# A change to a kernel

A Trainium2 kernel in Tile. Each change is traced through the code before it is run; then its result is given, and at the end why.

## The inputs

From the reference program:

~~~python
D_MODEL = 2048
BATCH = 1
SEQ = 256
DEPTH = 1
GRID_W = 64
CTX_LEN = 256
NORM_EPS = 1e-6
RW_HEADS = 16
RW_HEAD_DIM = 64
RW_WIDTH = RW_HEADS * RW_HEAD_DIM
RW_DECAY_RANK = 96
RW_ICLR_RANK = 96
RW_GATE_RANK = 64
RW_GN_EPS = 64e-5
RW_COLS = 3 * RW_WIDTH + 2 * RW_DECAY_RANK + 2 * RW_ICLR_RANK + RW_GATE_RANK
RW_SPLITS = (RW_WIDTH, 2 * RW_WIDTH, 3 * RW_WIDTH, 3 * RW_WIDTH + 2 * RW_DECAY_RANK,
             3 * RW_WIDTH + 2 * RW_DECAY_RANK + 2 * RW_ICLR_RANK)
GDN_HEADS = 8
GDN_HEAD_DIM = 128
GDN_WIDTH = GDN_HEADS * GDN_HEAD_DIM
GDN_CONV = 5
GDN_CHUNK = 64
GDN_CONV_COLS = 3 * GDN_WIDTH
GDN_AB_COLS = 4 * GDN_HEADS
GATE_COLS = 2 * D_MODEL
IN_SPLITS = (RW_COLS, RW_COLS + GDN_CONV_COLS, RW_COLS + GDN_CONV_COLS + GDN_WIDTH,
             RW_COLS + GDN_CONV_COLS + GDN_WIDTH + GDN_AB_COLS)
N_IN = IN_SPLITS[-1] + GATE_COLS
FFN_HIDDEN = -(-8 * D_MODEL // (3 * 256)) * 256
kernel_name = 'hybrid_rwkv7_gdn_dit_block'
~~~

The reference program's inputs, by name, type and shape:

~~~text
x: float32 [1, 256, 2048]
c: float32 [1, 2048]
ctx: float32 [1, 256, 2048]
c_ctx: float32 [2048]
w_ada: float32 [1, 2048, 12288]
b_ada: float32 [1, 12288]
norm1_w: float32 [1, 2048]
w_in: float32 [1, 2048, 11744]
rw_mu: float32 [1, 3520]
rw_w0: float32 [1, 2, 1024]
rw_w2: float32 [1, 2, 96, 1024]
rw_a0: float32 [1, 2, 1024]
rw_a2: float32 [1, 2, 96, 1024]
rw_g2: float32 [1, 64, 1024]
rw_k_k: float32 [1, 1024]
rw_k_a: float32 [1, 1024]
rw_r_k: float32 [1, 16, 64]
rw_ln_w: float32 [1, 1024]
rw_ln_b: float32 [1, 1024]
gdn_conv_w: float32 [1, 5, 3072]
gdn_a_log: float32 [1, 2, 8]
gdn_dt_bias: float32 [1, 2, 8]
gdn_norm_w: float32 [1, 128]
merge_p_a: float32 [1, 1024, 2048]
merge_p_b: float32 [1, 1024, 2048]
w_out: float32 [1, 2048, 2048]
norm2_w: float32 [1, 2048]
ffn_w_gate_up: float32 [1, 2048, 11264]
ffn_w_down: float32 [1, 5632, 2048]
final_norm_w: float32 [2048]
~~~

## The kernel

This version passes the check below. Parts that the changes do not touch are left out, as marked.

~~~python
import itertools
from contextlib import ExitStack
import numpy as np
import concourse.bacc as bacc
import concourse.bass as bass
import concourse.tile as tile
from concourse import mybir
from concourse.bass_utils import run_bass_kernel_spmd
F32 = mybir.dt.float32
F32R = mybir.dt.float32r
AF = mybir.ActivationFunctionType
ALU = mybir.AluOpType
PSUM = bass.MemoryType.PSUM
DRAM = bass.MemoryType.DRAM
P = 128
D = 2048
KT = D // P
T = 256
HID = 5632
NH = HID // P
NPAIR = 8
NGH = 8
DECAY = 0.6065306597126334
GATES_A, GATES_B = (6, 2, 3, 3, 0, 1, 4, 3), (2, 2, 0, 1, 0, 2, 10, 1)
RANK = dict(cast=-94, lowrank=-64, prepare=59, grams=34, inverse=-56, values=6, scan=-39, begin=196, head_scan=145, head_inverse=100, head_grams=123, decays=137, tokens=77, features=120, gate_out=137, lowrank_out=105, row_tile=486)
LAT = dict(dma=2.04, hop=0.255, own=0.092, grp=32, cg=4, turn=0.17)
LNEXP = "natural_log_exp_and_others"
SIGM = "sigmoid_and_others"
UNIT = 64 * 64 + 64
_C = {}
# ... lines 31 to 36 left out
NC_COLS = _n
_P = {}
# ... lines 39 to 44 left out
NP_COLS = _n
def const_array():
    c = np.zeros((P, NC_COLS), np.float32)
    def put(name, a):
        lo, hi = _C[name]
        c[:, lo:hi] = np.asarray(a, np.float32).reshape(P, hi - lo)
# ... lines 51 to 58 left out
    same = (i % 16)[:, None] == np.arange(16)[None]
# ... lines 60 to 70 left out
class Places:
    def __init__(self, pool, arena, *tags):
        self.pool, self.slots, at = pool, {}, 0
        for tag, n, bufs in tags:
            self.slots[tag] = itertools.cycle([arena[:, at + n * i:at + n * i + n] for i in range(bufs)])
            at += n * bufs
    def tile(self, shape, dtype, tag=None, name=None, bufs=1):
        tag = tag or name
        if tag not in self.slots:
            return self.pool.tile(shape, dtype, tag=tag, name=name, bufs=bufs)
        t = next(self.slots[tag])[:, :int(np.prod(shape[1:]))]
        ax = "abcd"[:len(shape) - 1]
        return t.rearrange(f"p ({' '.join(ax)}) -> p {' '.join(ax)}", **dict(zip(ax, shape[1:])))
HOP = LAT['hop']
class Op:
    def __init__(self, lane, cost, call, kind=None):
        self.lane, self.cost, self.call, self.kind = lane, cost, call, kind
class Lane:
    def __init__(self, engine, fixed, each, own, psum=0.0):
        self.engine, self.fixed, self.each, self.own, self.psum = engine, fixed, each, own, psum
# ... lines 91 to 119 left out
def slow(op):
    op.cost += 1.3
    return op
def quad(ops):
    for o in ops:
        o.cost *= 0.5
    return ops
class Loads:
    def __init__(self, queue):
        self.queue, self.free = queue, 0.0
    def __call__(self, out, src, slow=1.0):
        self.queue.dma_start(out, src)
        cost = int(np.prod(out.shape)) * 4 / 360e3 * slow
        self.free = max(self.free, weave.now) + cost
        return self.free + LAT["dma"] - weave.now
class Banks:
    def __init__(self, pool, tag, n):
        self.pool, self.tag, self.free = pool, tag, [0.0] * n
    def tile(self):
        return self.pool.tile([P, 512], F32, tag=self.tag, name=self.tag)
class Weave:
    def __init__(self):
        self.work, self.free, self.done, self.now, self.kind = [], {}, {}, 0.0, "split"
    def add(self, rank, gen, at=None):
        now = self.now
        w = [rank, gen, None, now if at is None else at, None, None]
        self.work.append(w)
        self.step(w, None)
        self.now = now
# ... lines 149 to 163 left out
    def there(self, w):
        x = w[5]
        if isinstance(x, tuple) and isinstance(x[0], Banks):
            return len(x[0].free) >= len(x)
        return bool(x.free) if isinstance(x, Banks) else x in self.done
    def take(self, w):
        x = w[5]
        w[5] = None
        if isinstance(x, tuple) and isinstance(x[0], Banks):
            w[3] = max([w[3]] + [b.free.pop(0) for b in x])
            return [b.tile() for b in x]
        if isinstance(x, Banks):
            w[3] = max(w[3], x.free.pop(0))
            return x.tile()
        w[3] = max(w[3], self.done[x] + HOP)
    def ready(self, *name):
        self.done[name] = self.now
    def release(self, banks):
        banks.free.append(self.now)
# ... lines 183 to 223 left out
def emit(ctx: ExitStack, tc, A, out, dbg=None):
    nc = tc.nc
    V, S, G, Q = nc.vector, nc.scalar, nc.gpsimd, nc.sync
    E = nc.tensor
# ... lines 228 to 233 left out
    cst = ent(tc.tile_pool(name="cst", bufs=1))
    wp = ent(tc.tile_pool(name="wp", bufs=2))
    pmm = ent(tc.tile_pool(name="pmm", bufs=3, space=PSUM))
    pa = ent(tc.tile_pool(name="pa", bufs=2, space=PSUM))
    pi = ent(tc.tile_pool(name="pi", bufs=1, space=PSUM))
    psq = ent(tc.tile_pool(name="psq", bufs=2, space=PSUM))
    dpool = ent(tc.tile_pool(name="dpool", bufs=1, space=DRAM))
    C = cst.tile([P, NC_COLS], F32, name="C")
    Q.dma_start(C, A["consts"])
    PR = cst.tile([P, NP_COLS], F32, name="PR")
    Q.dma_start(PR, A["prm"])
    def c_(name):
        return C[:, _C[name][0]:_C[name][1]]
    def p_(name, i=None, rows=P):
        lo, hi = _P[name]
        if i is None:
            return PR[:rows, lo:hi]
        return PR[:rows, lo + i:lo + i + 1]
# ... lines 252 to 260 left out
    def pst(pool, tag, shape=None):
        return pool.tile([P, 512], F32, tag=tag, name=tag)
    mod = cst.tile([P, 96], F32, name="mod")
    NMU = 29
    om = cst.tile([P, NMU], F32, name="om")
    mq = cst.tile([P, NMU, 4], F32, name="mq")
    mc = cst.tile([P, NMU, 2], F32, name="mc")
# ... lines 268 to 273 left out
    omka = cst.tile([P, 8], F32, name="omka")
    V.tensor_scalar(omka, p_("ka"), -1.0, 1.0, ALU.mult, ALU.add)
    scanm = cst.tile([P, 512], mybir.dt.bfloat16, name="scanm")
    V.memset(scanm, 1.0)
    zero = cst.tile([P, 130], F32, name="zero")
# ... lines 279 to 282 left out
    def load_w(src, M, nk, kchunk=8, ks=0):
# ... lines 284 to 286 left out
        for k0, k1 in zip([ks] + ends, ends):
# ... lines 288 to 290 left out
            raw = wpool[-1].tile([P, 8, P], F32, tag="wraw", name="wraw", bufs=1) if len(wpool) > 1 and piece % 4 == 3 else \
                wp.tile([P, 8, P], F32, tag="wraw", name="wraw", bufs=3)
            hi, lo = (pool.tile([P, 8, P], F32R, tag=t, name=t, bufs=2) for t in ("whi", "wlo"))
# ... lines 294 to 301 left out
    def gemm(ps, wt, X, n, first=True, last=True):
        Xh, Xl = X
        for i, (k, hi, lo) in enumerate(wt):
            E.matmul(ps, hi, Xh[:, k, :n], start=first and i == 0, stop=False)
            E.matmul(ps, hi, Xl[:, k, :n], start=False, stop=False)
            E.matmul(ps, lo, Xh[:, k, :n], start=False, stop=last and i == len(wt) - 1)
    def split(hi, lo, src):
        S.copy(hi, src)
        V.tensor_sub(lo, src, hi.bitcast(F32))
    hx_ctx = ExitStack()
    hx = hx_ctx.enter_context(tc.tile_pool(name="hx", bufs=1, side="right"))
    H2 = (hx.tile([P, KT, 2, T], F32R, name="hxh"), hx.tile([P, KT, 2, T], F32R, name="hxl"))
    HX = tuple(t.rearrange("p k a t -> p k (a t)") for t in H2)
    def rms_scale(pool, parts, n, name, keep=False):
        ps = pst(pa, "pa")
        for i, sq in enumerate(parts):
            E.matmul(ps[:, :n], ones, sq, start=i == 0, stop=i == len(parts) - 1)
        r = pool.tile([P, n], F32, tag=name, name=name)
        S.activation(r, ps[:, :n], AF.Ln, bias=eps, scale=1.0 / D)
        if keep:
            two = pst(psq, "s")
            S.activation(two[:, :n], r, AF.Exp, scale=-0.5)
        S.activation(r, r, AF.Exp, scale=-0.5)
        return (two[:, :n], r) if keep else r
    def square_sum(pool, src, acc, first):
        sq = pool.tile([P, T], F32, tag="sq", name="sq", bufs=3)
        S.activation(acc if first else sq, src, AF.Square)
        return sq
    ck = cst.tile([P, KT, 2], F32, name="ck")
    Q.dma_start(ck, A["ck"])
    S.activation(ck, ck, AF.Silu)
    scr = [dpool.tile([2 * 8 * 2 * UNIT], F32, name=f"scr{i}") for i in range(2)]
    tscr = [dpool.tile([2 * 8 * 2 * UNIT], F32, name=f"tscr{i}") for i in range(2)]
    NE = 8
    with tc.tile_pool(name="p0", bufs=1) as p0, \
            tc.manual_schedule(engines={mybir.EngineType.PE, mybir.EngineType.DVE, mybir.EngineType.Activation,
                                        mybir.EngineType.SP}):
        modc = p0.tile([P, 32], F32, name="modc")
        xt = p0.tile([P, KT, T], F32, name="xt")
        ct = p0.tile([P, KT, T], F32, name="ct")
        ckr = p0.tile([P, KT, 2, 16], F32, name="ckr")
        low = [pst(pi, "pi"), pst(pmm, "mm"), pst(psq, "s"), pst(psq, "s"), pst(pmm, "mm"), pst(pa, "pa")]
        LOWS = ((0, P, 512), (P, P, 512), (2 * P, P, 512), (3 * P, 96, 512), (480, P, 512), (608, P, T))
        NL = 736
        aws, lws = {}, {}
        def load_ada(e, c):
            w = aws[e, c] = p0.tile([P, 4, 4, P], F32, tag="aw", name="aw", bufs=6)
            Q.dma_start(w, A["ada_first"][e, :, 4 * c:4 * c + 4])
        def load_low(e):
            lws[e] = [wp.tile([P, 8, P], F32, tag="wraw", name="wraw", bufs=3).rearrange("p k m -> p (k m)")[:, :NL]
                      for _ in range(2)]
            for k in range(2):
                Q.dma_start(lws[e][k], A["w_low"][e, :, k])
# ... lines 355 to 357 left out
        for c in range(4):
            load_ada(0, c)
        load_low(0)
        V.tensor_copy(ckr, ck.unsqueeze(3).to_broadcast([P, KT, 2, 16]))
        ps = pst(pa, "pa")
        for k in range(KT):
            sq = p0.tile([P, 2, T], F32, tag="sq", name="sq", bufs=4)
# ... lines 365 to 368 left out
        rs = p0.tile([P, 2, T], F32, name="rs")
        S.preload_act_table_set(LNEXP)
        V.tensor_copy(rs.rearrange("p a t -> p (a t)"), ps)
        ps = pst(pa, "pa")
# ... lines 373 to 375 left out
        s1 = p0.tile([P, 2, 16], F32, name="s1")
        def ada_part(ps, e, c):
            for i in range(4):
                k = 4 * c + i
                for g in range(4):
                    E.matmul(ps[32 * g:32 * g + 32, 0:P], ckr[:, k].rearrange("p a b -> p (a b)"), aws[e, c][:, i, g],
                             start=k == 0, stop=k == KT - 1)
        def rows_of(e, ps, between):
            rows = p0.tile([P, 2, T], F32, tag="sq", name="rows", bufs=4)[:, 0, 0:P]
# ... lines 385 to 387 left out
            for _ in between:
                pass
            pv = pt[:, 0:P].rearrange("p (a k i) -> p a k i", a=2, k=2)
            g = slice(2 * e, 2 * e + 2)
            for i, m in enumerate((mod, modc)):
                V.tensor_add(m[:, 0:32].rearrange("p (a k) -> p a k", a=2)[:, :, g], pv[:, :, :, 16 * i],
                             p_("bada")[:, 0:32].rearrange("p (a k) -> p a k", a=2)[:, :, g])
                V.scalar_tensor_tensor(s1[:, i, g], m[:, 16 + 2 * e:18 + 2 * e], 1.0, p_("n1")[:, g], ALU.add, ALU.mult)
            todo = [(src, i, k, m) for k in range(2 * e, 2 * e + 2) for i, (src, m) in enumerate(((xt, mod), (ct, modc)))]
            for src, i, k, m in todo:
                V.scalar_tensor_tensor(src[:, k, :], src[:, k, :], s1[:, i, k:k + 1], rs[:, i], ALU.mult, ALU.mult)
# ... lines 399 to 402 left out
        def low_split(e):
            res = []
            for k in range(2):
                pool = p0 if e % 2 else wp
                hi, lo = (pool.tile([P, 8, P] if pool is wp else [P, NL], F32R, tag=f"{t}{k}" if pool is p0 else t, name=t,
                                    bufs=1 if pool is p0 else 2) for t in ("whi", "wlo"))
                if pool is wp:
                    hi, lo = (t.rearrange("p k m -> p (k m)")[:, :NL] for t in (hi, lo))
                S.copy(hi, lws[e][k])
                V.tensor_sub(lo, lws[e][k], hi.bitcast(F32))
                res.append((hi, lo))
            return res
        def low_products(e, w):
            for ps, (o, m, n) in zip(low, LOWS):
                for k in range(2):
                    gemm(ps[:m, :n], [(2 * e + k, w[k][0][:, o:o + m], w[k][1][:, o:o + m])], HX, n,
                         e == 0 and k == 0, e == NE - 1 and k == 1)
                yield
        TILES = ((0, 0, 0, 0), (1, 1, 1, 1), (1, 1, 1, 1), (0, 2, 1, 1), (0, 1, 2, 1),
                 (0, 2, 1, 1), (0, 1, 2, 1), (0, 1, 1, 1), (0, 2, 1, 1))
        before = None
        for part in range(NE + 1):
            if part < NE:
                ps = pst(pmm, "mm")
            for c in range(4):
                if part + 1 < NE:
                    load_ada(part + 1, c)
                if part < NE:
                    ada_part(ps, part, c)
                if c == 0 and part < NE:
                    w = low_split(part)
                    if part + 1 < NE:
                        load_low(part + 1)
                for _ in itertools.islice(before or (), TILES[part][c]):
                    pass
            if part < NE:
                rows_of(part, ps, before or ())
                before = low_products(part, w)
            else:
                for _ in before:
# ... lines 443 to 445 left out
    def shift(ps, M, j, dst, ctx_part=True):
# ... lines 447 to 450 left out
        def add(o, i, sc):
            return v.scalar_tensor_tensor(o, i, sc, o, ALU.mult, ALU.add)
# ... lines 453 to 459 left out
    def blocks(t, n):
        a = t[0:16]
        return bass.AP(a.tensor, a.offset, [[1040, n], [64, 16], [1, 16]])
    def unit_rows(t, h, u0, nu):
        a = t[0:16]
        return bass.AP(a.tensor, a.offset + (2 * u0 + h) * UNIT, [[64, 64], [2 * UNIT, nu], [1, 64]])
    def invert(pool, Lt, parts, nu, which, full, fill):
        h2 = nu // 2
        late = 0.0 if nu == 16 else 1.2
        sl, tl = scr[which], tscr[which]
        T0 = pool.tile([P, nu, 64], F32, tag="iv0", name="T0")
        Tx = pool.tile([P, nu, 64], F32, tag="ivx", name="Tx", bufs=2)
        us = (slice(0, h2), slice(h2, nu))
        flip = T0[:, us[0]]
        for h in range(2):
# ... lines 475 to 480 left out
        yield w + late
        nb = nu * 8
        xt = pool.tile([P, 512], F32, tag="XT", name="XT")
        X, TT = (xt[:, i:i + 256].rearrange("p (a b) -> p a b", a=16) for i in (0, 256))
# ... lines 485 to 488 left out
        prod = pool.tile([P, 64], F32, tag="prod", name="prod")
# ... lines 490 to 496 left out
        for h in range(2):
            r = slice(64 * h, 64 * h + 64)
            dq(T0[r, us[0]], unit_rows(tl, h, 0, h2), 2)
            w = dq(Tx[r, us[1]], unit_rows(tl, h, h2, h2), 2)
        yield w + late
        yield v.transpose(Tx[:, us[0]], T0[:, us[0]])
        yield v.transpose(T0[:, us[1]], Tx[:, us[1]])
        def N_(h, u):
            return T0[64 * h:64 * h + 64, u, :]
        def Nt_(h, u):
            return Tx[64 * h:64 * h + 64, u, :]
        fours = [(h, u, 32 * b, slice(64 * h + 32 * b, 64 * h + 32 * b + 32)) for u in range(nu) for h in range(2) for b in range(2)]
        Qm = xt[:, :16 * nu].rearrange("p (u c) -> p u c", c=16)
        ps = yield pib
        pv = ps[:, 0:32 * nu].rearrange("p (k u c) -> p k u c", k=2, c=16)
        yield [e.matmul(pv[r, 0, u], Lt(h, u)[b:b + 32, b:b + 32], T0[r, u, b + 16 * (u // h2):b + 16 * (u // h2) + 16],
                        start=True, stop=True) for h, u, b, r in fours]
        for d in range(2):
            yield v.scalar_tensor_tensor(Qm[:, us[d]], pv[:, 0, us[d]], low16[:, d:d + 1],
                                         eye16[:, d].unsqueeze(1).to_broadcast([P, h2, 16]), ALU.mult, ALU.add)
        if nu == 16:
            yield [e.matmul(pv[64 * h:64 * h + 64, 1, u], Tx[64 * h:64 * h + 64, u, :], Qm[64 * h:64 * h + 64, u, :],
                            start=True, stop=True) for u in range(nu) for h in range(2)]
        else:
            yield [e.matmul(pv[r, 1, u], Tx[r, u, b:b + 32], Qm[r, u, :], start=True, stop=True) for h, u, b, r in fours]
        for h in range(2):
            yield [(s.copy if h else v.tensor_copy)(T0[r, us[d], b + 16 * d:b + 16 * d + 16], pv[r, 1, us[d]])
                   for d in range(2) for b in (0, 32) for r in (slice(64 * h + b, 64 * h + b + 32),)]
        weave.release(pib)
        yield v.transpose(Tx, T0)
        quads = []
        for i in range(h2):
# ... lines 529 to 533 left out
        def out(t, d, h, ps, low):
            rows = slice(64 * h + 32 * d, 64 * h + 32 * d + 32) if low else slice(64 * h + 32 - 32 * d, 64 * h + 64 - 32 * d)
            cols = slice(32 - 32 * d, 64 - 32 * d) if low else slice(32 * d, 32 * d + 32)
            return (s.copy if h else v.tensor_copy)(t[rows, us[d], cols],
                                                    ps[rows, 0:32 * h2].rearrange("p (i c) -> p i c", c=32))
        ps = yield pib
        yield [e.matmul(ps[dst, 32 * i:32 * i + 32], Lt(h, u)[cs, cd], T0[src, u, cs], start=True, stop=True)
               for i, h, u, src, dst, cs, cd in quads]
        qo = pool.tile([P, h2, 32], F32, tag="ivo", name="qo")
        yield v.tensor_copy(qo, ps[:, 0:32 * h2].rearrange("p (i c) -> p i c", c=32))
        if full:
            yield [e.matmul(ps[src, 32 * i:32 * i + 32], qo[dst, i, :], Tx[dst, u, cd], start=True, stop=True)
                   for i, h, u, src, dst, cs, cd in quads]
            for h in range(2):
                yield [out(Tx, d, h, ps, True) for d in range(2)]
            weave.release(pib)
            ps = yield pib
        yield [e.matmul(ps[dst, 32 * i:32 * i + 32], Tx[dst, u, cd], qo[dst, i, :], start=True, stop=True)
               for i, h, u, src, dst, cs, cd in quads]
        for h in range(2):
            yield [out(T0, d, h, ps, False) for d in range(2)]
        weave.release(pib)
        return N_, Nt_, Tx
    oad = dpool.tile([8, P, T], F32, name="oad")
    abd = dpool.tile([4, 32, P], F32, name="abd")
    gtok = cst.tile([P, 4, 16], F32, name="gtok")
    btok = cst.tile([P, 4, 16], F32, name="btok")
    gct = cst.tile([P, 4, 16], F32, name="gct")
    grow = dpool.tile([2, 16, 512], F32, name="grow")
    egc = cst.tile([P, 4, 16], F32, name="egc")
    eta = cst.tile([P, 4, 16], F32, name="eta")
    egl = cst.tile([P, 4, 16], F32, name="egl")
    sgd_ = dpool.tile([8, P, 4, 512], F32, name="sgd_")
    arp = ent(tc.tile_pool(name="arp", bufs=1))
    arena = arp.tile([P, 9544], F32, name="arena")
# ... lines 569 to 572 left out
    rs = rk_ctx.enter_context(tc.tile_pool(name="rs", bufs=1, reuse_waits="tile"))
    def c3(t):
        return t.rearrange("p (c t) -> p c t", t=64)
    rpool = rs
    rs = Places(rs, arena, *rplaces)
    half = (slice(0, 64), slice(64, 128))
    pr = [{} for _ in range(NPAIR)]
    def turn(src, g0, ng, put):
        ps = yield pab
        yield [e.transpose(ps[:, P * g:P * g + P], src[:, P * (g0 + g):P * (g0 + g) + P], ident) for g in range(ng)]
        for j in range(2):
            yield [put(j, i, ps[half[i], 0:P * ng].rearrange("p (g k) -> p g k", k=P)[:, :, 64 * j:64 * j + 64])
                   for i in range(2)]
        weave.release(pab)
# ... lines 587 to 589 left out
    sgd = rs.tile([64, T], F32, tag="sgd", name="sgd")
    def lowrank_out(p, j, ps, so):
        yield s.activation(so, ps, AF.Sigmoid, bias=p_("w0" if j < 2 else "a0", 8 * (j % 2) + p))
        weave.release(psb)
        yield s.dma_start(sgd_[p, :, j], so)
        yield 2.5
        if j == 3:
            weave.ready("lowrank", p)
    def lowrank():
        yield s.preload_act_table_set(SIGM)
        lin = rs.tile([P, 2, 8, 2, 64], F32, tag="KB", name="lin", bufs=2).rearrange("p a b c d -> p (a b c d)")[:96].rearrange("p (j t) -> p j t", j=4)
        raw = rs.tile([P, 4, 64], F32, tag="Y", name="raw").rearrange("p a b -> p (a b)")[:64]
        ab = rs.tile([P, 512], F32, tag="XT", name="ab")[:32]
        for j, b in ((0, pib), (2, psb), (1, mmb), (3, psb)):
            ps = low[j]
            yield from shift(ps, 96, 24 + j, lin[:, j])
            if j < 2:
                yield s.activation(lin[:, j], lin[:, j], AF.Tanh)
                yield s.copy(raw[32 * j:32 * j + 32], ps[96:P, 0:T])
            if j == 2:
                yield s.copy(ab, ps[96:P])
                Q.dma_start(abd.rearrange("b r t -> r b t"), ab.rearrange("r (b t) -> r b t", b=4))
            weave.release(b)
        out = [rs.tile([P, 8, 2, 64], F32, tag=f"VX{i}", name="lo").rearrange("p a b c -> p (a b c)") for i in range(2)]
        out = [t[:, n:n + 512] for t in out for n in (0, 512)]
        for p in range(NPAIR):
# ... lines 616 to 620 left out
            if p % 2 == 0:
                w = wp.tile([P, 8, P], F32, tag="wraw", name="wraw", bufs=3)
# ... lines 623 to 627 left out
    def prepare(p):
# ... lines 629 to 631 left out
        k = rs.tile([P, 512], F32, tag="k", name="k")
# ... lines 633 to 636 left out
        r = rs.tile([P, T], F32, tag="r", name="r")
# ... lines 638 to 643 left out
        kk = rs.tile([P, 512], F32, tag="kkn", name="kkn")
        yield s.activation(kk, k, AF.Square, scale=p_("kk", p))
        ps = yield pab
        yield e.matmul(ps, bd64, kk, start=True, stop=True)
        inv = rs.tile([P, 512], F32, tag="t1", name="inv")
        yield s.activation(inv, ps, AF.Ln, bias=eps)
        weave.release(pab)
        yield s.activation(inv, inv, AF.Exp, scale=-0.5)
        yield v.scalar_tensor_tensor(kk, k, p_("kk", p), inv, ALU.mult, ALU.mult)
        for d in range(2):
            if p:
                yield "grams", p - 1, d
            sg = rs.tile([P, 512], F32, tag="sg", name="sg")
            dq(sg, sgd_[p, :, d, :])
            ic = rs.tile([P, 512], F32, tag="ic", name="ic", bufs=2)
            yield dq(ic, sgd_[p, :, 2 + d, :])
            cs = sg
            ei = rs.tile([P, 8, 65], F32, tag="ei", name="ei")
# ... lines 662 to 665 left out
            else:
                G.memset(ei[:, :, 64:65], 1.0)
                inc, exc, end = ei[:, :, 0:64], ei[:, :, 1:65], ei[:, :, 0:1]
                yield v.tensor_tensor_scan(cs[:, ::-1], scanm, sg[:, ::-1], 0.0, ALU.mult, ALU.add)
            yield s.activation(inc, c3(cs), AF.Exp, scale=-DECAY)
            en = rs.tile([P, 512], F32, tag="t1", name="en")
            yield s.activation(en, cs, AF.Exp, scale=DECAY)
            if not d:
# ... lines 674 to 677 left out
                o["et"] = et = rs.tile([P, 16], F32, tag="et", name="et", bufs=3)
                o["LT"] = rs.tile([P, 2, 8, 64], F32, tag="LT", name="LT", bufs=2)
            yield v.tensor_copy(et[:, 8 * d:8 * d + 8].unsqueeze(2), end)
            la = o["la", d] = rs.tile([P, 4, 2, P], F32, tag=f"LAl{d}", name="LAl", bufs=3)
            lc = o["lc", d] = rs.tile([P, 4, 2, 64], F32, tag=f"LAc{d}", name="LAc", bufs=3)
            for j, h in enumerate(half):
                yield v.tensor_mul(la[h, :, j, 0:64], c3(kk)[h, 0:4, :], exc[h, 0:4, :])
                yield v.tensor_mul(la[h, :, j, 64:P], c3(r)[h], inc[h, 0:4, :])
                yield v.tensor_mul(lc[h, :, j, :], c3(kk)[h, 4:8, :], exc[h, 4:8, :])
            kd = rs.tile([P, 512], F32, tag=f"kd{d}", name="kd")
            yield v.tensor_scalar(kd, ic, p_("ka", p), omka[:, p:p + 1], ALU.mult, ALU.add)
            yield v.tensor_mul(kd, kd, k)
            if d == 0:
                if p > 2:
                    yield "out", p - 3
                o["kb"] = kb = rs.tile([P, T], F32, tag="bon", name="bon", bufs=3)
# ... lines 694 to 705 left out
    def grams(p, d):
# ... lines 707 to 709 left out
        def m4(a, b, rows):
            return rmask[rows, d, a:b].unsqueeze(1).to_broadcast([64 if rows != slice(0, P) else P, 4, b - a])
        p1, p2 = yield pab, pab
        yield quad([e.matmul(ps[h if src is ic else half[1 - j], 64 * c:64 * c + 64], src[h, T + 64 * c:T + 64 * c + 64],
                             lc[h, c, j, :], start=True, stop=True)
                    for c in range(4) for ps, src in ((p1, ic), (p2, kt)) for j, h in enumerate(half)])
        yield v.tensor_mul(LT[:, d, 4:8, :], c3(p1[:, 0:T]), m4(0, 64, slice(0, P)))
        weave.release(pab)
        for j in range(2):
            h = half[1 - j]
            yield v.tensor_mul(lc[h, :, j, :], c3(p2[h, 0:T]), m4(0, 64, h))
        weave.release(pab)
        p1, p2 = yield pab, pab
        yield quad([e.matmul(ps[h if src is ic else half[1 - j], P * c:P * c + P], src[h, 64 * c:64 * c + 64], la[h, c, j, :],
                             start=True, stop=True) for c in range(4) for ps, src in ((p1, ic), (p2, kt)) for j, h in enumerate(half)])
        pv = p1.rearrange("p (c t) -> p c t", t=P)
        yield v.tensor_mul(LT[:, d, 0:4, :], pv[:, :, 0:64], m4(0, 64, slice(0, P)))
        weave.ready("LT", p, d)
        pw = p2.rearrange("p (c t) -> p c t", t=P)
        for j in range(2):
            h = half[1 - j]
            yield v.tensor_mul(la[h, :, j, :], pw[h], m4(0, P, h))
        weave.release(pab)
        if d == 0:
            o["Pm"] = rs.tile([P, 2, 4, 64], F32, tag="Pm", name="Pm", bufs=3)
        yield v.tensor_mul(o["Pm"][:, d], pv[:, :, 64:P], m4(64, P, slice(0, P)))
        weave.release(pab)
        if d == 0:
            if p > 1:
                yield "scan", p - 2
            o["KB"] = rs.tile([P, 2, 8, 2, 64], F32, tag="KB", name="KB", bufs=2)
        else:
            yield "grams", p, 0
        KB = o["KB"]
        yield from turn(ic, 0, 4, lambda j, i, w: s.copy(KB[half[j], d, i::2, j, :], w))
        yield from turn(kt, 0, 4, lambda j, i, w: s.copy(KB[half[1 - j], d, i::2, j, :], w))
        weave.ready("grams", p, d)
    def inverse(p):
# ... lines 748 to 752 left out
        LT = o["LT"]
        N, _, _ = yield from invert(rs, lambda h, u: LT[64 * h:64 * h + 64, u // 8, u % 8, :],
                                    lambda h, d: [(0, LT[64 * h:64 * h + 64, d])], 16, p % 2, False, g)
        for d in range(2):
            yield "grams", p, d
        KB, Pm = o["KB"], o["Pm"]
        p0, p1 = yield pab, pab
        pm = yield pib
        ops = []
        pairs = [(d, c) for d in range(2) for c in range(8)]
        for i, (d, c) in enumerate(pairs):
            ops += [e.matmul((p0, p1)[d][half[1 - j], 64 * c:64 * c + 64], N(j, 8 * d + c), KB[half[j], d, c, j, :],
                             start=True, stop=True) for j in range(2)]
            if i % 2:
                dm, m = divmod(i // 2, 4)
                ops += [e.matmul(pm[half[j], T * dm + 64 * m:T * dm + 64 * m + 64], N(j, 8 * dm + m), Pm[half[j], dm, m, :],
                                 start=True, stop=True) for j in range(2)]
        yield quad(ops)
        for d, ps in enumerate((p0, p1)):
            yield [s.copy(KB[half[j], d, :, j, :], c3(ps[half[1 - j]])) for j in range(2)]
            weave.release(pab)
        yield v.tensor_copy(Pm.rearrange("p d c k -> p (d c k)"), pm)
        weave.release(pib)
        weave.ready("inverse", p)
    def values(p):
        o = pr[p]
        yield "vgemm", p
        o["v"] = val = rs.tile([P, 512], F32, tag="v", name="v")
# ... lines 781 to 784 left out
        ps = yield pab
# ... lines 786 to 789 left out
    def scan(p):
# ... lines 791 to 794 left out
        VX = []
        for i, g0 in enumerate((2, 0)):
            vx = rs.tile([P, 8, 2, 64], F32, tag=f"VX{i}", name="VX")
            yield from turn(o["v"], g0, 2, lambda j, i, w: s.copy(
                vx.rearrange("p (d c) s k -> p d c s k", d=2)[half[1 - j], :, i::2, j, :],
                w.unsqueeze(1).to_broadcast([64, 2, 2, 64])))
            VX.append(vx)
        weave.ready("turned", p)
        yield "inverse", p
        for d in range(2):
            yield "grams", p, d
        LAl, LAc, KB, Pm, et = [o["la", d] for d in range(2)], [o["lc", d] for d in range(2)], o["KB"], o["Pm"], o["et"]
        Y = rs.tile([P, 4, 64], F32, tag="Y", name="Y")
        for n in range(8):
# ... lines 809 to 812 left out
            both = slice(m, 8 - m, 7 - 2 * m)
            dh = [(d, j, h) for d in range(2) for j, h in enumerate(half)]
            ps = yield psb
            ops = []
            for d, j, h in dh:
                w = slice(0, P) if n else half[1 - j]
                ops.append(e.matmul(ps[h, 64 * d:64 * d + 64], la[d][w, cm[d], j, 0:64], vx[w, 4 * d + cm[d], j, :],
                                    start=True, stop=True))
            yield ops
            acc = yield psb
            ops = []
            if 0 < n < 7:
                for d, j, h in dh:
                    ops.append(e.matmul(acc[h, 64 * d:64 * d + 64], ident[:, h], vx[:, 4 * d + cm[d], j, :],
                                        start=d == 0, stop=False))
            if n >= 4:
                for d, j, h in dh:
                    ops.append(e.matmul(acc[h, P + 64 * d:P + 64 * d + 64], vx[:, 4 * d + cm[d], j, :],
                                        la[d][:, cm[d], j, 64:P], start=n == 7 and d == 0, stop=False))
            if ops:
                yield ops
            for j, h in enumerate(half):
                yield s.copy(vx[h, both, j, :], c3(ps[h, 0:P]))
            weave.release(psb)
            ops = []
            if n < 7:
                for d, j, h in dh:
                    ops.append(e.matmul(acc[h, 64 * d:64 * d + 64], KB[:, d, cs_[d], j, :], vx[:, 4 * d + cm[d], j, :],
                                        start=n == 0 and d == 0, stop=n < 4 and d == 1))
            if n >= 4:
                for d, j, h in dh:
                    ops.append(e.matmul(acc[h, P + 64 * d:P + 64 * d + 64], vx[h, 4 * d + cm[d], j, :], Pm[h, d, cm[d], :],
                                        start=False, stop=d == 1))
            yield ops
            if n < 7:
                c0 = cs_[0]
                end = et[:, c0:9 + cs_[1]:8 + cs_[1] - c0].unsqueeze(2)
                i = (n + 1) % 4
                vx = VX[0] if n < 3 else VX[1]
                for j, h in enumerate(half):
                    yield v.tensor_mul(vx[h, i:8 - i:7 - 2 * i, j, :], c3(acc[h, 0:P]), end[h].to_broadcast([64, 2, 64]))
            if n >= 4:
                y = Y[:, m:4 - m:3 - 2 * m] if m < 2 else Y[:, m::3 - 2 * m] if m == 3 else Y[:, 2:0:-1]
                if n < 6:
                    yield v.tensor_copy(y, c3(acc[:, P:2 * P]))
                else:
                    yield v.tensor_add(y, c3(acc[:, P:2 * P]), y)
            weave.release(psb)
        weave.ready("scan", p)
        Yf = Y.rearrange("p c t -> p (c t)")
        g2 = rs.tile([P, P], F32, tag="gate", name="g2")[:64]
        Q.dma_start(g2, A["g2"][:, P * p:P * p + P])
        ps = yield pab
        yield e.matmul(ps[:, T:], g2, sgd, start=True, stop=True)
        gate = rs.tile([P, T], F32, tag="y3", name="gate")
# ... lines 868 to 870 left out
        y2 = rs.tile([P, T], F32, tag="y2", name="y2")
# ... lines 872 to 875 left out
        yield s.activation(y2, y2, AF.Exp, scale=-0.5)
# ... lines 877 to 884 left out
    gts_ = dpool.tile([40, P, T], F32, name="gts_")
    gate_next = iter(range(40))
    def gate_out(pool, j, ps):
        g = pool.tile([P, T], F32, tag="gt", name="gt")
        yield s.copy(g, ps[:, :T])
        weave.release(mmb)
        Q.dma_start(gts_[j], g)
    def cast(src, i):
        raws = []
        for c in range(2):
            raw = wp.tile([P, 8, P], F32, tag="wraw", name="wraw", bufs=3)
            raws.append((raw, weave.now + dq(raw, src[:, 8 * c:8 * c + 8, :])))
        for c, (raw, at) in enumerate(raws):
# ... lines 898 to 900 left out
            hi, lo = (wp.tile([P, 8, P], F32R, tag=t, name=t) for t in ("whi", "wlo"))
# ... lines 902 to 922 left out
        def choose():
            for i, (what, p, need) in enumerate(todo):
                if need is None or weave.done.get(need, 1e9) <= weave.now:
                    return todo.pop(i)[:2]
        def source(what, p):
            return A["w128"][48 + p if what == "g" else 3 * p + "kvr".index(what) if what in "kvr" else 24 + 3 * p + "KVQ".index(what)]
# ... lines 929 to 968 left out
    class Shared:
        def __init__(self):
            self.arena = Places(None, arena, *gplaces)
        def tile(self, shape, dtype, tag=None, name=None, bufs=1):
            tag = tag or name
            if tag not in shared:
                return self.arena.tile(shape, dtype, tag=tag, name=name)
            own, n, bufs = shared[tag]
            t = rpool.tile(first[own], F32, tag=own, name=name, bufs=bufs)
            if len(first[own]) > 2:
                ax = "abcd"[:len(first[own]) - 1]
                t = t.rearrange(f"p {' '.join(ax)} -> p ({' '.join(ax)})")
            ax = "abcd"[:len(shape) - 1]
            t = t[:, :int(np.prod(shape[1:]))]
            return t.rearrange(f"p ({' '.join(ax)}) -> p {' '.join(ax)}", **dict(zip(ax, shape[1:])))
    gs = Shared()
    hd = [{} for _ in range(NGH)]
    nbtok = cst.tile([P, 4, 16], F32, name="nbtok")
    al = cst.tile([P, 1], F32, name="al")
    ob = gs.tile([P, 8, T], F32, name="ob")
    gorder = ([2, 3, 0, 1], [3, 2, 1, 0])
    TF = []
    def begin():
# ... lines 992 to 994 left out
        l2s = gs.tile([P, 512], F32, tag="l2s", name="sc")
        sp, bet, t0, t1 = (l2s[:, i:i + P] for i in range(0, 512, P))
        t2 = gs.tile([P, 512], F32, tag="row", name="t2")[:, 0:P]
        yield dq(sp, abd.rearrange("b r t -> (b r) t"))
        yield s.activation(bet, sp, AF.Sigmoid)
        yield s.activation(sp, sp, AF.Identity, bias=p_("dtb"))
        yield s.preload_act_table_set(LNEXP)
        yield s.activation(t0, sp, AF.Abs)
        yield s.activation(t0, t0, AF.Exp, scale=-1.0)
# ... lines 1004 to 1020 left out
        ps = yield pab
        yield [e.transpose(ps[:, P * i:P * i + P], t, ident) for i, t in enumerate((sp, bet, t0, t1))]
        pv = ps.rearrange("p (a b c) -> p a b c", a=4, b=4)
# ... lines 1024 to 1042 left out
        for i in range(2):
            tf = gs.tile([P, 8, P], F32, name=f"TF{i}")
# ... lines 1045 to 1050 left out
        pv = ps[:, 0:T * n].rearrange("p (s t) -> p s t", s=n)
# ... lines 1052 to 1060 left out
    def l2n(t, n, scale=1.0):
        sq = gs.tile([P, 512], F32, tag="l2s", name="l2s")
        yield s.activation(sq[:, :n], t[:, :n], AF.Square)
        ps = yield pab
        yield e.matmul(ps[:, :n], ones, sq[:, :n], start=True, stop=True)
        yield s.activation(sq[:, :n], ps[:, :n], AF.Ln, bias=eps)
        weave.release(pab)
        yield s.activation(sq[:, :n], sq[:, :n], AF.Exp, scale=-0.5)
        yield v.scalar_tensor_tensor(t[:, :n], t[:, :n], scale, sq[:, :n], ALU.mult, ALU.mult)
    def features(h):
# ... lines 1071 to 1077 left out
        kvq = gs.tile([P, 1280], F32, tag="kvq", name="kvq")
# ... lines 1079 to 1087 left out
    def tokens(h):
# ... lines 1089 to 1094 left out
        o["keg"] = keg = gs.tile([P, 2, 4, P], F32, tag="keg", name="keg")
        o["kta"] = kta = gs.tile([P, 2, 4, P], F32, tag="kta", name="kta")
        o["vt"] = vt = gs.tile([P, 4, P], F32, tag="vt", name="gvt")
        ps = yield pab
# ... lines 1099 to 1101 left out
        ps = yield pab
# ... lines 1103 to 1110 left out
    def decays(h):
# ... lines 1112 to 1116 left out
        for d in range(2):
            col = 8 * d + h
            row = gs.tile([P, 4, P], F32, tag="row", name="row")
            yield dq(row.rearrange("p b t -> p (b t)"), grow[d, 8 * d + h, :].partition_broadcast(P))
            ed = gs.tile([P, 4, P], F32, tag=f"Ed{d}", name="Ed")
# ... lines 1122 to 1125 left out
            if d == 0:
                first = gs.tile([P, T], F32, tag="eq", name="eq")
# ... lines 1128 to 1132 left out
        o["Qe"] = gs.tile([P, 2, T], F32, tag="Qe", name="Qe")
# ... lines 1134 to 1138 left out
    def head_grams(h):
# ... lines 1140 to 1144 left out
        o["LT"] = LT = gs.tile([P, 8, P], F32, tag="LTg", name="LT")
        o["PT"] = PT = gs.tile([P, 2, 2, P], F32, tag=f"PT{h % 2}", name="PT")
        for part in (1, 0):
# ... lines 1148 to 1160 left out
    def head_inverse(h):
# ... lines 1162 to 1168 left out
        LT = o["LT"]
# ... lines 1170 to 1179 left out
        ps = yield pib
        yield [f for b in range(4) for f in
               (e.matmul(ps[64:128, 64 * b:64 * b + 64], LT[0:64, b, 64:128], N64(0, b), start=True, stop=True),
                e.matmul(ps[0:64, 64 * b:64 * b + 64], LT[64:128, 4 + b, 0:64], N64(1, 4 + b), start=True, stop=True))]
        q3 = gs.tile([P, 4, 64], F32, tag="q3", name="q3")
        yield v.tensor_copy(q3.rearrange("p b c -> p (b c)"), ps[:, 0:T])
        yield [f for b in range(4) for f in
               (e.matmul(ps[0:64, T + 64 * b:T + 64 * b + 64], q3[64:128, b, :], T64(1, b), start=True, stop=True),
                e.matmul(ps[64:128, T + 64 * b:T + 64 * b + 64], q3[0:64, b, :], T64(0, 4 + b), start=True, stop=True))]
# ... lines 1189 to 1192 left out
    def head_scan(h):
# ... lines 1194 to 1201 left out
        NW = gs.tile([P, 2, 4, P], F32, tag="NW", name="NW")
# ... lines 1203 to 1209 left out
        O = gs.tile([P, 2, P], F32, tag="O", name="O")
        St = None
        for n in range(4):
# ... lines 1213 to 1217 left out
            Vn = gs.tile([P, 2, P], F32, tag="Vn", name="Vn")
# ... lines 1219 to 1221 left out
            if n < 3:
                ps = yield psb
                yield [e.matmul(ps[:, P * d:P * d + P], kta[:, d, bs[d], :], Vn[:, d, :], start=True, stop=True) for d in range(2)]
                Sn = gs.tile([P, 2, P], F32, tag=f"St{n % 2}", name="St")
# ... lines 1226 to 1247 left out
        y2 = gs.tile([P, T], F32, tag="gy2", name="gy2")
        yield s.activation(y2, Of, AF.Square)
        ps = yield psb
# ... lines 1251 to 1253 left out
        yield s.activation(y2, y2, AF.Exp, scale=-0.5)
# ... lines 1255 to 1259 left out
    def ada_rest():
        yield ("places",)
        yield "out", NPAIR - 1
        kb = [gs.tile([P, 2, 1024], F32, tag="aw", name="aw") for _ in range(2)]
        acc, ws = kb[0][:, 0], [kb[0][:, 1], kb[1][:, 0], kb[1][:, 1]]
        arow = gs.tile([P, T], F32, tag="arow", name="arow")
# ... lines 1266 to 1301 left out
    def merge_rows():
        for n in ("gram", "tok", "decay"):
            yield n, NGH - 1
        Q.dma_start(rows, oad.rearrange("k p t -> p k t"))
# ... lines 1306 to 1328 left out
    adp = ad_ctx.enter_context(tc.tile_pool(name="adp", bufs=1, reuse_waits="tile"))
    def scale2():
        def total(b, acc):
            ps = pst(pa, "pa")
            for j in range(4):
                E.matmul(ps[32 * j:32 * j + 32, 0:T], ones[:, 0:32], acc[:, T * j:T * j + T], start=True, stop=True)
            arow = adp.tile([P, T], F32, tag="arow", name="arow")
            V.tensor_copy(arow, ps[:, 0:T])
            for q in range(2):
                E.transpose(ps[:, T + P * q:T + P * q + P], arow[:, P * q:P * q + P], ident)
            for q in range(2):
                o = slice(32 + 8 * b + q, 40 + 8 * b, 2)
                V.tensor_add(mod[:, o], ps[:, T + P * q:T + P * q + P:32], p_("bada")[:, o])
        for b in (4, 5):
            acc = adp.tile([P, 1024], F32, tag="acc", name="acc", bufs=2)
            for k in range(KT):
                w = adp.tile([P, 1024], F32, tag="aw", name="aw", bufs=3)
# ... lines 1346 to 1353 left out
    more = more_ctx.enter_context(tc.tile_pool(name="more", bufs=1, reuse_waits="tile"))
    scale_next = scale2()
    gates_ctx = ExitStack()
    gp = gates_ctx.enter_context(tc.tile_pool(name="gp", bufs=1, reuse_waits="tile", side="right"))
    PA = gp.tile([P, KT, T], F32, name="PA")
    Oa = (gp.tile([P, 8, T], F32R, name="oah"), gp.tile([P, 8, T], F32R, name="oal"))
    for i in range(0, 8, 2):
        split(Oa[0][:, i:i + 2, :], Oa[1][:, i:i + 2, :], rows[:, i:i + 2, :])
    gts = gp.tile([P, 32, T], F32, name="gts")
# ... lines 1363 to 1367 left out
        ps = pst(pmm, "mm")
# ... lines 1369 to 1376 left out
    x1 = x1p.tile([P, KT, T], F32, name="x1")
    ssum = x1p.tile([P, T], F32, name="ssum")
# ... lines 1379 to 1382 left out
    mp = m_ctx.enter_context(tc.tile_pool(name="mp", bufs=1, reuse_waits="tile"))
    M = (mp.tile([P, KT, T], F32R, name="mh"), mp.tile([P, KT, T], F32R, name="ml"))
    for j in range(KT):
        ps = pst(pmm, "mm")
        gemm(ps[:, 0:T], load_w(A["pb"][j], P, 8), Oa, T)
        m = x1p.tile([P, T], F32, tag="m", name="m")
# ... lines 1389 to 1394 left out
    zap = ent(tc.tile_pool(name="zap", bufs=1, reuse_waits="tile", side="right"))
    W4 = zap.tile([P, 2, 4, KT, P], F32R, tag="za", name="w4")
    w4, coming = [], []
    tc.keep_in_program_order(S.preload_act_table_set(LNEXP))
    for j in range(KT):
        ps = pst(pmm, "mm")
# ... lines 1401 to 1407 left out
        if j % 3 == 1 and j < 12:
            for c in range(2):
                raw = zap.tile([P, 8, P], F32, tag="wr", name="wr", bufs=2)
# ... lines 1411 to 1424 left out
    with tc.tile_pool(name="fp", bufs=1, reuse_waits="tile") as fp:
        Hf = (fp.tile([P, KT, T], F32R, name="hfh"), fp.tile([P, KT, T], F32R, name="hfl"))
        s2 = x1p.tile([P, 16], F32, name="s2")
        V.scalar_tensor_tensor(s2, mod[:, 64:80], 1.0, p_("n2"), ALU.add, ALU.mult)
        for k in range(KT):
            hb = x1p.tile([P, T], F32, tag="hb", name="hb")
# ... lines 1431 to 1439 left out
        Z = (zap.tile([P, 2, 32, T], F32R, tag="za", name="za"), fp.tile([P, 2, NH - 32, T], F32R, name="zb"))
        cb = x1p.tile([P, 4, 512], F32, name="cb")
        Q.dma_start(cb, A["cvec"].partition_broadcast(P).rearrange("p (a d) -> p a d", a=4))
        graw = x1p.tile([P, 16, 4], F32, name="graw")
        for j in range(NH):
# ... lines 1445 to 1450 left out
            g = fp.tile([P, T], F32, tag="g", name="g", bufs=2)
# ... lines 1452 to 1456 left out
            if 2 <= j < 34:
                for a in range(2):
                    c = (j - 2) // 2
                    i = 2 * (j % 2) + a
                    w = fp.tile([P, 512], F32, tag="aw", name="aw", bufs=3)
# ... lines 1462 to 1483 left out
def layouts(x, c, ctx, c_ctx, w_ada, b_ada, norm1_w, w_in, rw_mu, rw_w0, rw_w2, rw_a0, rw_a2,
# ... lines 1485 to 1488 left out
    def tok(a):
        return np.ascontiguousarray(np.asarray(a, f).T.reshape(KT, P, T).transpose(1, 0, 2))
    def cols(w, idx, m=P):
        w = np.asarray(w, f)
        K = w.shape[0]
        out = np.empty((len(idx), P, K // P, m), f)
        for i, s in enumerate(idx):
            out[i] = w[:, s:s + m].reshape(K // P, P, m).transpose(1, 0, 2)
        return out
    def pp(a):
        return np.asarray(a, f).reshape(-1, P).T
    A = {}
    A["consts"] = const_array()
    prm = np.zeros((P, NP_COLS), f)
    def put(name, a):
        lo, hi = _P[name]
        a = np.asarray(a, f)
        prm[:a.shape[0], lo:hi] = a
# ... lines 1507 to 1523 left out
    for name, a in (("alog", gdn_a_log), ("dtb", gdn_dt_bias)):
        put(name, np.tile(np.pad(np.asarray(a[0], f).reshape(16, 1), ((0, 16), (0, 0))), (4, 1)))
# ... lines 1526 to 1559 left out
def kernel(**inputs):
    arrays = layouts(**{k: np.asarray(v) for k, v in inputs.items()})
    nc = bacc.Bacc("TRN2", target_bir_lowering=False, num_devices=1, dynamic_dma_scratch_size=1024)
    A = {k: nc.dram_tensor(k, a.shape, F32, kind="ExternalInput").ap() for k, a in arrays.items()}
    out = nc.dram_tensor("out", (P, KT, T), F32, kind="ExternalOutput").ap()
    with tile.TileContext(nc, schedule_with_timeline_sim=True) as tc, ExitStack() as ctx:
        emit(ctx, tc, A, out)
    r = run_bass_kernel_spmd(nc, [arrays], core_ids=[0])
    o = r.results[0]["out"]
    return np.ascontiguousarray(o.transpose(1, 0, 2).reshape(D, T).T).reshape(1, T, D)
~~~

## The check

Each version is built for the chip and then run in the instruction-level simulator with its race detector on. The run must end, and the outputs must be finite and agree with the reference within bounds. A version can fail by a data race, a semaphore race, a deadlock, NaN or inf, wrong values, a read of memory that it has not written, or a refusal by the build. The simulator fills memory that was never written with NaN and refuses most reads of bytes that still belong to an earlier tile. Tile gives a tile its slot at its first write; tiles of one tag take their slots in the order in which the code first writes them, while other ready work may be reordered; a deadlock over slots is found when the kernel is built.

## Change 1, to the kernel above

~~~diff
--- before.py
+++ after.py
@@ -514,11 +514,7 @@
         for d in range(2):
             yield v.scalar_tensor_tensor(Qm[:, us[d]], pv[:, 0, us[d]], low16[:, d:d + 1],
                                          eye16[:, d].unsqueeze(1).to_broadcast([P, h2, 16]), ALU.mult, ALU.add)
-        if nu == 16:
-            yield [e.matmul(pv[64 * h:64 * h + 64, 1, u], Tx[64 * h:64 * h + 64, u, :], Qm[64 * h:64 * h + 64, u, :],
-                            start=True, stop=True) for u in range(nu) for h in range(2)]
-        else:
-            yield [e.matmul(pv[r, 1, u], Tx[r, u, b:b + 32], Qm[r, u, :], start=True, stop=True) for h, u, b, r in fours]
+        yield [e.matmul(pv[r, 1, u], Tx[r, u, b:b + 32], Qm[r, u, :], start=True, stop=True) for h, u, b, r in fours]
         for h in range(2):
             yield [(s.copy if h else v.tensor_copy)(T0[r, us[d], b + 16 * d:b + 16 * d + 16], pv[r, 1, us[d]])
                    for d in range(2) for b in (0, 32) for r in (slice(64 * h + b, 64 * h + b + 32),)]
@@ -758,18 +754,21 @@
         KB, Pm = o["KB"], o["Pm"]
         p0, p1 = yield pab, pab
         pm = yield pib
-        ops = []
-        pairs = [(d, c) for d in range(2) for c in range(8)]
-        for i, (d, c) in enumerate(pairs):
-            ops += [e.matmul((p0, p1)[d][half[1 - j], 64 * c:64 * c + 64], N(j, 8 * d + c), KB[half[j], d, c, j, :],
-                             start=True, stop=True) for j in range(2)]
-            if i % 2:
-                dm, m = divmod(i // 2, 4)
-                ops += [e.matmul(pm[half[j], T * dm + 64 * m:T * dm + 64 * m + 64], N(j, 8 * dm + m), Pm[half[j], dm, m, :],
-                                 start=True, stop=True) for j in range(2)]
-        yield quad(ops)
+        cross, along = [], []
+        for d in range(2):
+            for c in range(8):
+                far = not d or c < 4
+                (cross if far else along).extend(
+                    e.matmul((p0, p1)[d][half[1 - j if far else j], 64 * c:64 * c + 64], N(j, 8 * d + c), KB[half[j], d, c, j, :],
+                             start=True, stop=True) for j in range(2))
+        for d in range(2):
+            for m in range(4):
+                along += [e.matmul(pm[half[j], T * d + 64 * m:T * d + 64 * m + 64], N(j, 8 * d + m), Pm[half[j], d, m, :],
+                                   start=True, stop=True) for j in range(2)]
+        yield quad([o for i in range(0, 24, 2) for o in cross[i:i + 2] + along[i:i + 2]])
         for d, ps in enumerate((p0, p1)):
-            yield [s.copy(KB[half[j], d, :, j, :], c3(ps[half[1 - j]])) for j in range(2)]
+            for a, b, far in (((0, 8, 1),), ((0, 4, 1), (4, 8, 0)))[d]:
+                yield [s.copy(KB[half[j], d, a:b, j, :], c3(ps[half[1 - j if far else j], 64 * a:64 * b])) for j in range(2)]
             weave.release(pab)
         yield v.tensor_copy(Pm.rearrange("p d c k -> p (d c k)"), pm)
         weave.release(pib)
~~~

### Trace

1. The diff, hunk by hunk.
- Hunk 1, `invert`: the `nu == 16` branch is removed. The second matmul group now always uses `fours`: output `pv[r, 1, u]` in the `pib` bank, operands `Tx[r, u, b:b + 32]` and `Qm[r, u, :]`, 32 partitions each.
- Hunk 2a, `inverse`: `ops` becomes `cross` and `along`. For d = 1, c = 4..7 the output moves from `p1[half[1 - j]]` to `p1[half[j]]`. The `pm` matmuls go into `along`, and the two lists are interleaved in pairs. Banks: `p0`, `p1` (`pab`), `pm` (`pib`).
- Hunk 2b: the copies into `KB` are split by column range to follow the new halves.

2. Hunk 1, values. Old form for nu = 16: out[64h + m] = sum over k in 0..63 of `Tx[64h + k, u, m]` times `Qm[64h + k, u, :]`. New form: out[64h + b + m] = sum over k in b..b+31 of `Tx[64h + k, u, b + m]` times the same `Qm` rows. Are the two equal? Only if the off-diagonal 32×32 blocks of `Tx` are zero at this stage. `T0` and `Tx` come from `unit_rows(tl, ...)`, and `blocks` steps 1040 = 16·64 + 16, so 16×16 diagonal blocks are written to `tl`. What fills the rest of `tl` is left out. The old form is a correct block inverse only if those blocks contribute nothing, and in that case both forms give the same sums. `v.transpose` works on 32×32 blocks in place, so it keeps the diagonal blocks on the diagonal. No value change follows.

3. Hunk 1, operands. `r` starts at 64h + b, which gives 0, 32, 64, 96. Both inputs and the output start at `r`, so the row and column positions match the tile position rule in the Trainium skill, TensorE page. `Tx[r, u]` is fully written by the loads and by `v.transpose(Tx[:, us[0]], T0[:, us[0]])`. `Qm` is written for both d on all partitions. Columns: `pv` spans 32·16 = 512, k = 1 covers 256..511, and u = 15 ends at 512, inside the bank.

4. Hunk 1, PSUM neighbours. The loop for u = 0 writes tile (0,0) to quadrant 0, (32,32) to quadrant 1, (64,64) to quadrant 2, (96,96) to quadrant 3; u = 1..15 repeat this. Each quadrant is written from one row tile only, so no two row tiles meet in one bank × quadrant. The group before it, into `pv[r, 0, u]`, uses the same diagonal mapping provided `Lt(h, u)[b:b + 32]` starts at 64h + b, which holds for the printed lambda. It is also separated by the VectorE read of `pv[:, 0]` that produces `Qm`, on which the new matmuls depend. Every matmul has `start=True, stop=True`, so only bits are cleared and nothing accumulates. This hunk is closed.

5. Hunk 2a, counts. `cross`: d = 0 gives 8·2 = 16, d = 1 with c < 4 gives 8, total 24. `along`: d = 1 with c = 4..7 gives 8, `pm` gives 2·4·2 = 16, total 24. `range(0, 24, 2)` covers both lists completely: 48 matmuls, equal to the old 32 + 16.

6. Hunk 2b, values. d = 0: (0, 8, 1) copies `p0[half[1 - j], 0:512]` into `KB[half[j], 0, 0:8, j]`. d = 1: (0, 4, 1) reads `p1[half[1 - j], 0:256]`, written by cross c = 0..3; (4, 8, 0) reads `p1[half[j], 256:512]`, written by along c = 4..7. Each product `N(j, 8d + c)` with `KB[half[j], d, c, j]` lands back in `KB[half[j], d, c, j]`. Shapes are [64, 8, 64] and [64, 4, 64] on both sides. All bytes read were written. The new same-half copies are plain ScalarE PSUM reads. Values are unchanged.

7. Hunk 2a, row tiles per bank in the old code. `N(j, u)` is `T0[64j:64j + 64]` and `KB[half[j]]` starts at 64j, so the row tile is 64j. Old mapping: `p0` and `p1` upper half (64..127) were written from row tile 0 and lower half from row tile 64. `pm` lower half was written from row tile 0 and upper half from row tile 64. Each bank × quadrant had a single row tile as writer. Crossed and straight products were kept in separate banks.

8. The same table after the change, bank `p1`. Partitions 0..63: columns 0..255 come from row tile 64 (cross, j = 1), columns 256..511 from row tile 0 (along, j = 0). Partitions 64..127: columns 0..255 come from row tile 0, columns 256..511 from row tile 64. Two row tiles of the 64×64 mode now write the same bank × quadrants. The Trainium skill, PSUM page, states that two TensorE writes from different row tiles of one tiling mode into one bank × quadrant raise the collision error, that a different address in the bank does not help, and that software has to synchronise them. These matmuls have 64 fp32 columns, above the 4 at which the error was measured.

9. How close are they in the queue? Positions in the yielded list are 4 per step.
- i = 0: cross `p0` c = 0, along `p1` c = 4 (positions 2, 3).
- i = 2, 4: `p0` c = 1, 2 with `p1` c = 5, 6.
- i = 6: `p0` c = 3, along `p1` c = 7 (positions 14, 15).
- i = 8..14: `p0` c = 4..7 with `pm` d = 0, m = 0..3.
- i = 16: cross `p1` c = 0 (positions 32, 33), `pm` d = 1, m = 0.
- i = 22: cross `p1` c = 3, `pm` d = 1, m = 3.

The conflicting writes are 16 matmuls apart, and less in time where the four tiles overlap as `quad` assumes.

10. Does anything order position 15 before position 32? No semaphore appears in the printed lines. The two groups write disjoint columns, so there is no write-after-write on bytes, and no other engine touches `p1` between them. Under Tile two TensorE instructions into one PSUM tile get queue order only, which does not cover different row tiles. The inputs `T0`, `KB` and `Pm` are all ready before the first matmul, so no data wait falls in the gap. The TensorE page says matmuls start and end in program order. That allows overlap: an earlier matmul ending first does not mean it ends before a later one starts. The distance of 16 makes a physical overlap unlikely, but distance is not a wait. The two writes into `p1[0:64]` stay unordered. How `weave` emits a list is left out.

11. Remaining places. `p0` keeps one row tile per half and `pm` does too. Releases: `weave.release(pab)` runs twice and `weave.release(pib)` once, as before, and the first writes of `p1` and `p0` come in a fixed order with both slots taken together. No tile is added, so there is no space growth. No wait is removed.

12. Weighing. Steps 2 to 6 find no value, bounds or operand fault. The one new hazard is bank `p1`: row tile 0 at position 14 and row tile 64 at position 33 both write partitions 0..63 with no semaphore between them. It arises at the first `inverse(0)` on every schedule. The doubt is whether a gap of 16 in-order matmuls counts as ordered, since the interleave places them far apart. The forecast is a PSUM bank conflict reported as a data race, with a pass as the close alternative.

Verdict before the run: it fails with a data race (chance of passing: 45 in 100).

### Result

The version failed with a data race.

~~~text
PsumBankConflict: PSUM bank conflict (core 0): PE WRITE(pa_2623) and the earlier PE WRITE(pa_2623) both use PSUM bank 3, partitions 64-95, and nothing orders them: the earlier instruction is PE instruction #1588 and engine PE is only synchronized with PE instructions through #1559. PSUM collision: two Tensor Engine matmuls from different row tiles (stationary operands at SBUF partitions 64 and 0, tiling mode 64x64) write the same PSUM bank quadrant (partitions 64-127 and 64-127) without ordering. The PE array runs different row tiles of one tiling mode concurrently; on trn2 this is NRT error 1004 (PSUM_COLLISION) at 4 or more fp32 columns per matmul and silently wrong sums at 1-2 columns.
Prior Instruction I-2651 :  PE Matmult out=[dt.float32@pa_2623_set+33216:[[512, 64], [1, 64]]] in=[dt.float32@KB_2009_set+133056:[[2048, 64], [1, 64]], dt.float32@arena_1351_set+619528:[[9544, 64], [1, 64]]] start_tensor_calc=True stop_tensor_calc=True tile_size=(64, 64) tile_position=(64, 64) 
Current Instruction I-2671 :  PE Matmult out=[dt.float32@pa_2623_set+32768:[[512, 64], [1, 64]]] in=[dt.float32@KB_2009_set+1024:[[2048, 64], [1, 64]], dt.float32@arena_1351_set+8264:[[9544, 64], [1, 64]]] start_tensor_calc=True stop_tensor_calc=True tile_size=(64, 64) tile_position=(0, 64) 
~~~

## Trying a fix

Steps 8 and 10 found it. Bank 3 is `p1`: I-2651 at 33216 - 32768 = 448 is `along` c = 7, j = 1, and I-2671 at column 0 is `cross` c = 0, j = 0. `p1` needs one row tile per half, so d = 1 goes wholly straight.

~~~diff
--- before.py
+++ after.py
@@ -758,5 +758,5 @@
         for d in range(2):
             for c in range(8):
-                far = not d or c < 4
+                far = not d
                 (cross if far else along).extend(
                     e.matmul((p0, p1)[d][half[1 - j if far else j], 64 * c:64 * c + 64], N(j, 8 * d + c), KB[half[j], d, c, j, :],
@@ -766,8 +766,7 @@
                 along += [e.matmul(pm[half[j], T * d + 64 * m:T * d + 64 * m + 64], N(j, 8 * d + m), Pm[half[j], d, m, :],
                                    start=True, stop=True) for j in range(2)]
-        yield quad([o for i in range(0, 24, 2) for o in cross[i:i + 2] + along[i:i + 2]])
+        yield quad([o for i in range(0, 32, 2) for o in cross[i:i + 2] + along[i:i + 2]])
         for d, ps in enumerate((p0, p1)):
-            for a, b, far in (((0, 8, 1),), ((0, 4, 1), (4, 8, 0)))[d]:
-                yield [s.copy(KB[half[j], d, a:b, j, :], c3(ps[half[1 - j if far else j], 64 * a:64 * b])) for j in range(2)]
+            yield [s.copy(KB[half[j], d, :, j, :], c3(ps[half[j if d else 1 - j]])) for j in range(2)]
             weave.release(pab)
         yield v.tensor_copy(Pm.rearrange("p d c k -> p (d c k)"), pm)
~~~

`p0` is now all crossed, `p1` and `pm` all straight, so each bank half has one row tile. The count is 16 in `cross` and 32 in `along`; `range(0, 32, 2)` yields all 48, with empty `cross` slices after 16. The copies read each product where it landed. No tile or release is added. The remaining risk is a value fault from hunk 1, whose equality rests on left-out lines, or a later conflict so far hidden. Chance of passing: 90 in 100.

The patched version passed the check.

The run confirms the cure of the `p1` conflict; the patched version was not run on a chip. It gives up the even split of 24 and 24: steps i = 16 to 30 carry only straight products, with no crossed partner. The interleave and the straight d = 1 products stay. Hunk 1 passed along with the rest, but no run tested it alone.

## Why change 1 failed

The rule is in the message and in the Trainium skill, "PSUM — Partial Sum Buffer": different row tiles of one tiling mode must not write one bank quadrant at once, disjoint columns do not help, and software must order them. Before the change `p0` and `p1` were crossed for every c and `pm` had its own bank.

On a chip. An overlap of these 64-column writes would give error 1004; whether writes with 16 matmuls between them overlap in time is not run.

The trace in hindsight. The forecast of a data race was right, at a chance of passing of 45. Steps 8 and 10 decided it and hold; the pair in step 12, positions 14 and 33 on partitions 0..63, is a second pair of the same fault, not the reported one. Step 10 asks about positions 15 and 32, the reported pair, which write partitions 64..127; the `p1[0:64]` at its end belongs to positions 14 and 33. The result settles the doubt of steps 10 and 12: the checker does not count a gap of 16 matmuls as order. Step 2 rested on left-out lines that fill `tl`, step 10 on the left-out emission in `weave`. The patched version keeps hunk 1 and its outputs are within bounds, which agrees with step 2 but does not show the left-out lines.

To carry over. When a change alters which row tile writes which part of a PSUM bank, list for each bank quadrant the start partition of every stationary operand that writes it. Two row tiles of one tiling mode that would share one need separate banks, separate quadrants or a wait or an explicit drain that orders their writes, whatever their columns or their distance in the queue.
